# A change to a kernel

A Trainium2 kernel in Tile. Each change is traced through the code before it is run; then its result is given, and at the end why.

## The inputs

From the reference program:

~~~python
D_MODEL = 1024
BATCH = 1
SEQ = 512
DEPTH = 1
MEM_LEN = 256
SSD_HEADS = 16
SSD_HEAD_DIM = 64
SSD_INNER = SSD_HEADS * SSD_HEAD_DIM
SSD_GROUPS = 2
SSD_HEADS_PER_GROUP = SSD_HEADS // SSD_GROUPS
SSD_STATE = 128
SSD_CONV = 4
SSD_CONV_DIM = SSD_INNER + 2 * SSD_GROUPS * SSD_STATE
SSD_CHUNK = 128
RET_HEADS = 8
RET_QK_DIM = 64
RET_V_DIM = 128
RET_QK = RET_HEADS * RET_QK_DIM
RET_INNER = RET_HEADS * RET_V_DIM
RET_CHUNK = 128
ROPE_BASE = 10000.0
MIX_WIDTH = SSD_INNER + RET_INNER
IN_SIZES = (SSD_INNER, SSD_CONV_DIM, SSD_HEADS, RET_QK, RET_QK, RET_INNER, RET_INNER)
IN_COLS = SSD_INNER + SSD_CONV_DIM + SSD_HEADS + 2 * RET_QK + 2 * RET_INNER
XATTN_HEADS = 4
XATTN_HEAD_DIM = D_MODEL // XATTN_HEADS
D_FF = 2752
FFN_CONV = 3
ALPHA = (2.0 * DEPTH) ** 0.25
BETA = (8.0 * DEPTH) ** -0.25
EPS = 1e-5
kernel_name = "hybrid_ssd_retention_deepnorm_layer"
_first_inputs = setup_inputs
_narrow_inputs = setup_inputs
~~~

The reference program's inputs, by name, type and shape:

~~~text
x: float32 [1, 512, 1024]
mem: float32 [1, 256, 1024]
w_in: float32 [1, 1024, 5648]
ssd_conv_w: float32 [1, 4, 1536]
ssd_conv_b: float32 [1, 1536]
ssd_dt_bias: float32 [1, 16]
ssd_a_log: float32 [1, 16]
ssd_d: float32 [1, 16]
ssd_norm_w: float32 [1, 1024]
ret_gn_w: float32 [1, 1024]
ret_gn_b: float32 [1, 1024]
w_mix_out: float32 [1, 2048, 1024]
ln1_g: float32 [1, 1024]
ln1_b: float32 [1, 1024]
w_xq: float32 [1, 1024, 1024]
w_xk: float32 [1, 1024, 1024]
w_xv: float32 [1, 1024, 1024]
w_xo: float32 [1, 1024, 1024]
ln2_g: float32 [1, 1024]
ln2_b: float32 [1, 1024]
w_ffn_up: float32 [1, 1024, 5504]
b_ffn_up: float32 [1, 5504]
ffn_conv_w: float32 [1, 3, 5504]
ffn_conv_b: float32 [1, 5504]
w_ffn_down: float32 [1, 2752, 1024]
ln3_g: float32 [1, 1024]
ln3_b: float32 [1, 1024]
~~~

## The kernel

This version passes the check below. Parts that the changes do not touch are left out, as marked.

~~~python
from contextlib import ExitStack
import concourse.bass as bass
import concourse.tile as tile
from concourse import mybir
from concourse._compat import with_exitstack
F32 = mybir.dt.float32
F32R = mybir.dt.float32r
AF = mybir.ActivationFunctionType
ALU = mybir.AluOpType
AX = mybir.AxisListType
P = 128
T = 512
NT = 4
D = 1024
KD = 8
EPS = 1e-5
ALPHA = 2.0 ** 0.25
NH = 16
RH = 8
# ... lines 20 to 26 stand in the diff
C_KDEC = C_SIN + 128
# ... lines 28 to 34 stand in the diff
def tile_layer(ctx, tc, wst, wdt, xt, xn, memt, rows, small_row, par, cst, mdec, out):
# ... lines 36 to 42 stand in the diff
    mm = ctx.enter_context(tc.tile_pool(name="mm", bufs=4, space=PS))
    ps = ctx.enter_context(tc.tile_pool(name="ps", bufs=4, space=PS))
    uid = [0]
    def nm(s):
        uid[0] += 1
        return f"{s}_{uid[0]}"
    def bank(pool=ps):
        return pool.tile([P, 512], F32, tag="b", name=nm("b"))
    def t2(dt=F32):
        return tmp.tile([P, 512], dt, tag="t2", name=nm("t2"))
# ... lines 53 to 59 stand in the diff
    tt, stt, ts = nc.vector.tensor_tensor, nc.vector.scalar_tensor_tensor, nc.vector.tensor_scalar
    gtt = nc.gpsimd.tensor_tensor
    mmul = nc.tensor.matmul
    def f(t):
        return t.bitcast(F32)
    class Stream:
        def __init__(self):
            self.n = 0
# ... lines 68 to 80 stand in the diff
            while self.n < self.total and self.n <= self.i + LOOK:
                self.push()
            h, l = self.q.pop(0)
            self.i += 1
            return h.rearrange("p (k f) -> p k f", k=n), l.rearrange("p (k f) -> p k f", k=n)
    W = Stream()
    def split_ps(src, h, l):
        nc.scalar.copy(out=h, in_=src)
        tt(out=l, in0=src, in1=f(h), op=sub)
    xT = [slot("x", [P, 4, T], F32R, 4) for _ in range(4)]
# ... lines 91 to 103 stand in the diff
    nc.scalar.dma_start(out=cs, in_=cst)
    ident = cs[:, C_ID:C_ID + P]
# ... lines 106 to 113 stand in the diff
    nc.vector.memset(epst, EPS)
    mhalf = cpool.tile([P, 8], F32, name="mhalf")
    nc.vector.memset(mhalf, -0.5)
    def bcast_row(src):
        r = slot("row", [P, 1024], F32, 2)
        nc.gpsimd.dma_start(out=r, in_=src.partition_broadcast(P))
        return r
    def rsqrt_eps(o, v, n):
        gtt(out=o, in0=v, in1=epst[:, :n], op=add)
        gtt(out=o, in0=o, in1=mhalf[:, :n], op=ALU.pow)
    def mm3(o, a, b, start, stop):
        mmul(o, lhsT=a[0], rhs=b[0], start=start, stop=False)
        mmul(o, lhsT=a[0], rhs=b[1], start=False, stop=False)
        mmul(o, lhsT=a[1], rhs=b[0], start=False, stop=stop)
    def feat_tile(src, n, o=None):
        wh, wl = W.get(8)
        if o is None:
            o = bank(mm)[:, :n]
        for k in range(KD):
            mm3(o, (wh[:, k, :], wl[:, k, :]), src(k), k == 0, k == KD - 1)
        return o
    def tok_half(lhs, nk, nt):
        bs = [bank(mm) for _ in range(nt)]
        for kp in range(0, nk, 2):
            wh, wl = W.get(2)
            for t in range(nt):
                for k in (kp, kp + 1):
                    a = lhs(k, t)
                    if a is None:
                        continue
                    mm3(bs[t], a, (wh[:a[0].shape[0], k - kp, :], wl[:a[0].shape[0], k - kp, :]),
                        k == 0, k == nk - 1 or lhs(k + 1, t) is None)
        return bs
# ... lines 147 to 189 stand in the diff
    nc.scalar.copy(out=wdh, in_=wdv)
    tt(out=wdl, in0=wdv, in1=f(wdh), op=sub)
    b = bank()
    for t in range(NT):
        for k in range(KD):
            mm3(b[:, t * 16:(t + 1) * 16], x_lhs(k, t), (wdh[:, k, :], wdl[:, k, :]), k == 0, k == KD - 1)
    def s64(name):
        return cpool.tile([P, 64], F32, name=name)
    def hb(ap16):
        return ap16.unsqueeze(1).to_broadcast([P, NT, 16])
    def v4(t):
        return t.rearrange("p (c h) -> p c h", c=NT)
    du, de, dn = s64("du"), s64("de"), s64("dn")
    tt(out=v4(du), in0=v4(b[:, :64]), in1=hb(srow[:, 0:16]), op=add)
    ts(out=dn, in0=du, scalar1=-1.0, scalar2=None, op0=mult)
    tt(out=dn, in0=dn, in1=du, op=ALU.min)
    nc.scalar.activation(out=de, in_=dn, func=AF.Exp)
    d1, d2, d3 = s64("d1"), s64("d2"), s64("d3")
    ts(out=d1, in0=de, scalar1=2.0, scalar2=None, op0=add)
    nc.vector.reciprocal(out=d1, in_=d1)
    tt(out=d1, in0=d1, in1=de, op=mult)
    tt(out=d2, in0=d1, in1=d1, op=mult)
    ts(out=d3, in0=d2, scalar1=2.0 / 17, scalar2=2.0 / 15, op0=mult, op1=add)
    for j in (13, 11, 9, 7, 5, 3, 1):
        tt(out=d3, in0=d3, in1=d2, op=mult)
        ts(out=d3, in0=d3, scalar1=2.0 / j, scalar2=None, op0=add)
    tt(out=d3, in0=d3, in1=d1, op=mult)
    dt = s64("dt")
# ... lines 218 to 247 stand in the diff
        for g in range(2):
            mmul(b[:, g * P:(g + 1) * P], lhsT=BT[:, g, tok], rhs=CT[:, g, tok], start=True, stop=True)
        cbm = t2()
        tt(out=cbm[:, :256].rearrange("p (g l) -> p g l", g=2),
           in0=b[:, :256].rearrange("p (g l) -> p g l", g=2),
           in1=triU.unsqueeze(1).to_broadcast([P, 2, P]), op=mult)
# ... lines 254 to 271 stand in the diff
                h = 4 * q + j
                mmul(yb[:, (h % 8) * 64:(h % 8 + 1) * 64], lhsT=es[:, j * P:(j + 1) * P],
                     rhs=xdt[:, h * 64:(h + 1) * 64], start=True, stop=True)
            if q % 2 == 1:
                tt(out=Xc[:, g * 512:(g + 1) * 512], in0=Xc[:, g * 512:(g + 1) * 512], in1=yb, op=add)
        if c > 0:
            for g in range(2):
                b = bank()
                mmul(b, lhsT=CT[:, g, tok], rhs=H[:, g * 512:(g + 1) * 512], start=True, stop=True)
                o = t2()
                tt(out=hv(o, 8), in0=hv(b, 8), in1=col(ev[:, 0, :], c, 8 * g, 8), op=mult)
                gtt(out=Xc[:, g * 512:(g + 1) * 512], in0=Xc[:, g * 512:(g + 1) * 512], in1=o, op=add)
        if c < NT - 1:
            gtt(out=hv(xdt), in0=hv(xdt), in1=col(ev[:, 1, :], c), op=mult)
            for g in range(2):
                b = bank()
                Hg = H[:, g * 512:(g + 1) * 512]
                mmul(b, lhsT=Btm[:, c, g * P:(g + 1) * P], rhs=xdt[:, g * 512:(g + 1) * 512], start=True, stop=True)
                if c == 0:
                    nc.scalar.copy(out=Hg, in_=b)
# ... lines 292 to 339 stand in the diff
            if scale is None:
# ... lines 341 to 432 stand in the diff
        st = stat(12)
        for n in range(2):
            nc.vector.bn_stats(out=st[:, 6 * n:6 * n + 6], in_=a[:, n * 512:(n + 1) * 512])
        mv = stat(2)
        nc.vector.bn_aggr(out=mv, in_=st.rearrange("p (a b) -> p a b", a=2))
        rs = stat(1)
        rsqrt_eps(rs, mv[:, 1:2], 1)
        stt(out=a, in0=a, scalar=mv[:, 0:1], in1=g_, op0=sub, op1=mult)
        stt(out=a, in0=a, scalar=rs, in1=b_, op0=mult, op1=add)
        if dst is None:
            nc.sync.dma_start(out=out[t * P:(t + 1) * P, :], in_=a)
            return
        for g in range(2):
            b = bank()
            for j in range(4):
                nc.tensor.transpose(b[:, j * P:(j + 1) * P], a[:, (4 * g + j) * P:(4 * g + j + 1) * P], ident)
            split_ps(b.rearrange("p (j t) -> p j t", j=4), dst[g][:, :, t * P:(t + 1) * P],
                     dst[2 + g][:, :, t * P:(t + 1) * P])
    lnrow = {}
    lnrow[0] = (bcast_row(rows[1:2, :]), bcast_row(rows[2:3, :]))
    xT = [slot("x", [P, 4, T], F32R, 4) for _ in range(4)]
    for t in range(NT):
# ... lines 455 to 461 stand in the diff
        nc.scalar.copy(out=h, in_=rv)
        tt(out=l, in0=rv, in1=f(h), op=sub)
        memk.append((h, l))
    def mk(k):
        return memk[k // 4][0][:, k % 4, :], memk[k // 4][1][:, k % 4, :]
    def m_lhs(k, t):
        h, l = mk(k)
        return h[:, t * P:(t + 1) * P], l[:, t * P:(t + 1) * P]
    KM = []
    for h in range(XH):
        b = bank(mm)
        for j in range(2):
            feat_tile(mk, 256, b[:, j * 256:(j + 1) * 256])
# ... lines 475 to 482 stand in the diff
    OT = [None] * 8
    def x_head(h):
# ... lines 485 to 491 stand in the diff
        pm = t2(), t2()
        for tp in range(2):
            b = bank()
            for i in range(2):
                t = 2 * tp + i
                for j in range(2):
                    mm3(b[:, i * 256:(i + 1) * 256],
                        (xq[j][:, 0, t * P:(t + 1) * P], xq[j][:, 1, t * P:(t + 1) * P]),
                        (KM[h][:, 0, j, :], KM[h][:, 1, j, :]), j == 0, j == 1)
            mx, nmx, sums = stat(2), stat(2), stat(2)
            nc.vector.reduce_max(out=mx, in_=b.rearrange("p (i m) -> p i m", i=2), axis=AX.X)
            ts(out=nmx, in0=mx, scalar1=-XSCALE, scalar2=None, op0=mult)
            for i in range(2):
                nc.scalar.activation(out=pm[tp][:, i * 256:(i + 1) * 256], in_=b[:, i * 256:(i + 1) * 256],
                                     func=AF.Exp, bias=nmx[:, i:i + 1], scale=XSCALE, accum_out=sums[:, i:i + 1])
            nc.vector.reciprocal(out=sums, in_=sums)
            for i in range(2):
                ts(out=pm[tp][:, i * 256:(i + 1) * 256], in0=pm[tp][:, i * 256:(i + 1) * 256],
                   scalar1=sums[:, i:i + 1], scalar2=None, op0=mult)
        for m in range(2):
            b = bank()
            for t in range(NT):
                o = (t % 2) * 256 + m * P
                nc.tensor.transpose(b[:, t * P:(t + 1) * P], pm[t // 2][:, o:o + P], ident)
            split_ps(b, pT[2 * m], pT[2 * m + 1])
        for j in range(2):
            d0 = h * 256 + j * P
            b = bank()
# ... lines 520 to 524 left out
    lnrow[1] = (bcast_row(rows[3:4, :]), bcast_row(rows[4:5, :]))
    for h in range(XH):
        x_head(h)
    for n in range(2):
        into_acc(tok_half(tok2(lambda k: OT[k]), 6, NT), n, ALPHA)
    for n in range(2):
        into_acc(tok_half(tok2(lambda k: OT[6 + k]), 2, NT), n)
    xT = [slot("x", [P, 4, T], F32R, 4) for _ in range(4)]
    for t in range(NT):
        norm(1, t, xT)
    lnrow[2] = (bcast_row(rows[5:6, :]), bcast_row(rows[6:7, :]))
    ffp = pr[:, P_FF:P_FF + 5 * NFF].rearrange("p (i j) -> p i j", j=5)
    cw = [cpool.tile([P, NFF], F32, name=f"cw{i}") for i in range(3)]
    tt(out=cw[1], in0=ffp[:, :, 0], in1=ffp[:, :, 4], op=mult)
    tt(out=cw[2], in0=ffp[:, :, 1], in1=ffp[:, :, 4], op=mult)
    tt(out=cw[2], in0=cw[2], in1=cw[1], op=add)
    tt(out=cw[0], in0=ffp[:, :, 2], in1=ffp[:, :, 4], op=mult)
    tt(out=cw[0], in0=cw[0], in1=cw[2], op=add)
    tt(out=cw[0], in0=cw[0], in1=ffp[:, :, 3], op=add)
    fix = cpool.tile([P, NFF, 2], F32, name="fix")
    nc.vector.tensor_copy(out=fix[:, :, 0], in_=cw[2])
    nc.vector.tensor_copy(out=fix[:, :, 1], in_=cw[1])
    def ff_conv(i):
        u = feat_tile(xk, T)
        c = t2()
        nc.scalar.activation(out=c, in_=u, func=AF.Identity, bias=cw[0][:, i:i + 1], scale=ffp[:, i, 2:3])
        for d in (1, 2):
# ... lines 552 to 562 stand in the diff
            cu = ff_conv(2 * j + 1)
            n = P
        else:
            ca = ff_conv(42)
            cu = t2()
            nc.scalar.copy(out=cu[:64, :], in_=ca[64:, :])
            nc.scalar.activation(out=ca[:64, :], in_=ca[:64, :], func=AF.Silu)
            n = 64
        tt(out=ca[:n, :], in0=ca[:n, :], in1=cu[:n, :], op=mult)
        nc.scalar.copy(out=hd[:n, 0, :], in_=ca[:n, :])
        tt(out=hd[:n, 1, :], in0=ca[:n, :], in1=f(hd[:n, 0, :]), op=sub)
        return hd
    first = True
    for j0, j1 in ((0, 8), (8, 16), (16, 22)):
# ... lines 577 to 582 left out
        for n in range(2):
            into_acc(tok_half(lhs, j1 - j0, NT), n, ALPHA if first else None)
        first = False
    for t in range(NT):
        norm(2, t, None)
def _feat(w, cols):
    import numpy as np
    w = w[:, cols]
    n = w.shape[1] // P
    return np.ascontiguousarray(w.reshape(KD, P, n, P).transpose(2, 1, 0, 3)).reshape(n, P, 1024)
def _tok(w, rows, cols):
    import numpy as np
    w = w[rows][:, cols]
    k = w.shape[0] // 256
    n = w.shape[1] // 512
    return np.ascontiguousarray(w.reshape(k, 2, P, n, 512).transpose(3, 0, 2, 1, 4)).reshape(n * k, P, 1024)
def _consts():
    import numpy as np
    f32 = np.float32
    i = np.arange(P)
    cst = np.zeros((P, C_W), f32)
    cst[:, C_ID:C_ID + P] = i[:, None] == i[None, :]
    cst[:, C_TRI:C_TRI + P] = i[:, None] <= i[None, :]
    cst[:, C_STR:C_STR + P] = i[:, None] > i[None, :]
    cst[:, C_ONE:C_ONE + P] = 1.0
    freqs = (f32(1.0) / (f32(10000.0) ** np.linspace(0.0, 1.0, 32, dtype=f32))).astype(f32)
    ang = (np.arange(T, dtype=f32)[:, None] * freqs[None, :]).astype(f32).astype(np.float64)
    cst[:, C_COS:C_COS + 128] = np.cos(ang).reshape(NT, P, 32).transpose(1, 0, 2).reshape(P, 128)
    cst[:, C_SIN:C_SIN + 128] = np.sin(ang).reshape(NT, P, 32).transpose(1, 0, 2).reshape(P, 128)
    lg = np.log1p(-np.exp2(-5.0 - np.arange(RH)))
    cst[:, C_KDEC:C_KDEC + 8] = 0.125 * np.exp((127 - i)[:, None] * lg)
    cst[:, C_G:C_G + 8] = np.exp((i + 1)[:, None] * lg)
    cst[:, C_G2:C_G2 + 8] = np.exp(2 * (i + 1)[:, None] * lg)
# ... lines 616 to 621 stand in the diff
    import numpy as np
    f32 = np.float32
    a = {k: np.asarray(v) for k, v in a.items()}
    wi, wo = a["w_in"][0], a["w_mix_out"][0]
# ... lines 626 to 639 stand in the diff
    g.append(_tok(a["w_xo"][0], slice(0, 768), every))
    g.append(_tok(a["w_xo"][0], slice(768, 1024), every))
    ug = []
    fcols = []
    for j in range(21):
        fcols.append(np.arange(P * j, P * j + P))
        fcols.append(np.arange(2752 + P * j, 2752 + P * j + P))
    fcols.append(np.concatenate([np.arange(2688, 2752), np.arange(5440, 5504)]))
    upg = _feat(up, np.concatenate(fcols))
    dnp = np.concatenate([dn, np.zeros((64, 1024), f32)], 0)
    g.append(upg[0:16])
    g.append(_tok(dnp, slice(0, 1024), every))
    g.append(upg[16:32])
    g.append(_tok(dnp, slice(1024, 2048), every))
    g.append(upg[32:])
    g.append(_tok(dnp, slice(2048, 2816), every))
    wst = np.concatenate(g, 0)
    par = np.zeros((P, P_W), f32)
    cw, cb = a["ssd_conv_w"][0], a["ssd_conv_b"][0]
    for i in range(12):
        for j in range(4):
            par[:, P_CONV + 5 * i + j] = cw[j, P * i:P * i + P]
        par[:, P_CONV + 5 * i + 4] = cb[P * i:P * i + P]
    par[:, P_GNW:P_GNW + 8] = a["ret_gn_w"][0].reshape(8, P).T
    par[:, P_GNB:P_GNB + 8] = a["ret_gn_b"][0].reshape(8, P).T
    fw = a["ffn_conv_w"][0]
    for i, cols in enumerate(fcols):
# ... lines 667 to 670 left out
    rows = np.concatenate([a[n] for n in ("ssd_norm_w", "ln1_g", "ln1_b", "ln2_g", "ln2_b", "ln3_g", "ln3_b")], 0)
    srow = np.concatenate([a[n] for n in ("ssd_dt_bias", "ssd_a_log", "ssd_d")], 1)
    x, mem = a["x"][0], a["mem"][0]
    cst, md = _consts()
# ... lines 675 to 686 left out
def kernel(**inputs):
# ... lines 688 to 692 left out
    for name, v in _pack(inputs).items():
        arrays[f"in_{name}"] = v
        args.append(nc.dram_tensor(f"in_{name}", v.shape, mybir.dt.from_np(v.dtype), kind="ExternalInput").ap())
    args.append(nc.dram_tensor("out_y", (T, D), F32, kind="ExternalOutput").ap())
# ... lines 697 to 700 left out
~~~

## The check

Each version is built for the chip and then run in the instruction-level simulator with its race detector on. The run must end, and the outputs must be finite and agree with the reference within bounds. A version can fail by a data race, a semaphore race, a deadlock, NaN or inf, wrong values, a read of memory that it has not written, or a refusal by the build. The simulator fills memory that was never written with NaN and refuses most reads of bytes that still belong to an earlier tile. Tile gives a tile its slot at its first write; tiles of one tag take their slots in the order in which the code first writes them, while other ready work may be reordered; a deadlock over slots is found when the kernel is built.

## Change 1, to the kernel above

~~~diff
--- before.py
+++ after.py
@@ -20,7 +20,9 @@
 XH = 4
 XSCALE = 256 ** -0.5
 NFF = 43
-LOOK = 4
+LOOK = 3
+RAW = 2
+NS = 20
 C_ID, C_TRI, C_STR, C_ONE = 0, 128, 256, 384
 C_COS = 512
 C_SIN = C_COS + 128
@@ -28,7 +30,9 @@
 C_G = C_KDEC + 8
 C_G2 = C_G + 8
 C_RD = C_G2 + 8
-C_W = C_RD + 4
+C_SELC = C_RD + 4
+C_SELH = C_SELC + 4
+C_W = C_SELH + 16
 P_CONV, P_GNW, P_GNB, P_FF = 0, 60, 68, 76
 P_W = P_FF + NFF * 5
 @with_exitstack
@@ -36,7 +40,7 @@
     nc = tc.nc
     PS = bass.MemoryType.PSUM
     cpool = ctx.enter_context(tc.tile_pool(name="cpool", bufs=1))
-    ring = ctx.enter_context(tc.tile_pool(name="ring", bufs=5))
+    ring = ctx.enter_context(tc.tile_pool(name="ring", bufs=4))
     act = ctx.enter_context(tc.tile_pool(name="act", bufs=4))
     tmp = ctx.enter_context(tc.tile_pool(name="tmp", bufs=8))
     sm = ctx.enter_context(tc.tile_pool(name="sm", bufs=4))
@@ -53,7 +57,7 @@
     def slot(tag, shape, dt=F32, bufs=None):
         return act.tile(shape, dt, tag=tag, name=nm(tag), bufs=bufs)
     def big(shape, dt=F32):
-        return slot("s", shape, dt, 9)
+        return slot("s", shape, dt, NS)
     def stat(n):
         return sm.tile([P, n], F32, tag=f"s{n}", name=nm("st"))
     mult, add, sub = ALU.mult, ALU.add, ALU.subtract
@@ -68,13 +72,15 @@
             self.i = 0
             self.q = []
             self.total = wst.shape[0]
-        def push(self):
-            r = ring.tile([P, 1024], F32, tag="raw", name=nm("raw"), bufs=3)
-            nc.sync.dma_start(out=r, in_=wst[self.n])
+        def push(self, parts=1):
+            r = ring.tile([P, 1024], F32, tag="raw", name=nm("raw"), bufs=RAW)
             h = ring.tile([P, 1024], F32R, tag="wh", name=nm("wh"))
             l = ring.tile([P, 1024], F32R, tag="wl", name=nm("wl"))
-            nc.scalar.copy(out=h, in_=r)
-            tt(out=l, in0=r, in1=f(h), op=sub)
+            for i in range(parts):
+                c = slice(i * 1024 // parts, (i + 1) * 1024 // parts)
+                nc.sync.dma_start(out=r[:, c], in_=wst[self.n][:, c])
+                nc.scalar.copy(out=h[:, c], in_=r[:, c])
+                tt(out=l[:, c], in0=r[:, c], in1=f(h[:, c]), op=sub)
             self.q.append((h, l))
             self.n += 1
         def get(self, n):
@@ -91,13 +97,18 @@
     def xk(k):
         return xT[k // 4][:, k % 4, :], xT[2 + k // 4][:, k % 4, :]
     for j in range(4):
-        r = ring.tile([P, 1024], F32, tag="raw", name=nm("raw"), bufs=3)
-        nc.sync.dma_start(out=r, in_=xt[j])
+        r = ring.tile([P, 1024], F32, tag="raw", name=nm("raw"), bufs=RAW)
         rv = r.rearrange("p (k t) -> p k t", k=2)
+        xv = xt[j].rearrange("p (k t) -> p k t", k=2)
         h = xT[j // 2][:, 2 * (j % 2):2 * (j % 2) + 2, :]
         l = xT[2 + j // 2][:, 2 * (j % 2):2 * (j % 2) + 2, :]
-        nc.scalar.copy(out=h, in_=rv)
-        tt(out=l, in0=rv, in1=f(h), op=sub)
+        n = 2 if j == 0 else 1
+        step = 2 // n
+        for i in range(0, 2, step):
+            nc.scalar.dma_start(out=rv[:, i:i + step], in_=xv[:, i:i + step])
+            nc.scalar.copy(out=h[:, i:i + step], in_=rv[:, i:i + step])
+            tt(out=l[:, i:i + step], in0=rv[:, i:i + step], in1=f(h[:, i:i + step]), op=sub)
+        W.push(n)
     cs = cpool.tile([P, C_W], F32, name="cs")
     pr = cpool.tile([P, P_W], F32, name="pr")
     nc.scalar.dma_start(out=pr, in_=par)
@@ -106,8 +117,12 @@
     triU = cs[:, C_TRI:C_TRI + P]
     strict = cs[:, C_STR:C_STR + P]
     ones = cs[:, C_ONE:C_ONE + P]
-    strict_r = cpool.tile([P, P], F32R, name="strict_r")
-    nc.vector.tensor_copy(out=strict_r, in_=strict)
+    sel_c = cs[:, C_SELC:C_SELC + 4]
+    sel_h = cs[:, C_SELH:C_SELH + 16]
+    selc_r = cpool.tile([P, NT], F32R, name="selc_r")
+    nc.vector.tensor_copy(out=selc_r, in_=sel_c)
+    selh_r = cpool.tile([P, 16], F32R, name="selh_r")
+    nc.vector.tensor_copy(out=selh_r, in_=sel_h)
     srow = cpool.tile([P, 48], F32, name="srow")
     nc.gpsimd.dma_start(out=srow, in_=small_row.partition_broadcast(P))
     epst = cpool.tile([P, 8], F32, name="epst")
@@ -147,43 +162,23 @@
     def x_lhs(k, t):
         h, l = xk(k)
         return h[:, t * P:(t + 1) * P], l[:, t * P:(t + 1) * P]
-    BT = slot("bc", [P, 2, T], F32, 4)
-    CT = slot("bc", [P, 2, T], F32, 4)
-    Btm = slot("bc", [P, NT, 256], F32, 4)
-    X = [big([P, 1024]) for _ in range(NT)]
-    def conv_silu(i, o):
-        u = feat_tile(xk, T)
-        w = [pr[:, P_CONV + 5 * i + j:P_CONV + 5 * i + j + 1] for j in range(5)]
-        c = t2()
-        nc.scalar.activation(out=c, in_=u, func=AF.Identity, bias=w[4], scale=w[3])
-        for d in (1, 2, 3):
-            stt(out=c[:, d:], in0=u[:, :T - d], scalar=w[3 - d], in1=c[:, d:], op0=mult, op1=add)
-        nc.scalar.activation(out=o, in_=c, func=AF.Silu)
-    for g in range(2):
-        conv_silu(8 + g, BT[:, g, :])
-    for g in range(2):
-        conv_silu(10 + g, CT[:, g, :])
-    for g in range(2):
-        b = bank()
-        for c in range(NT):
-            nc.tensor.transpose(b[:, c * P:(c + 1) * P], BT[:, g, c * P:(c + 1) * P], ident)
-        nc.vector.tensor_copy(out=Btm[:, :, g * P:(g + 1) * P], in_=b.rearrange("p (c n) -> p c n", c=NT))
-    for half in range(2):
-        xs = [t2() for _ in range(4)]
-        for j in range(4):
-            conv_silu(4 * half + j, xs[j])
-        for c in range(NT):
-            b = bank()
-            for j in range(4):
-                nc.tensor.transpose(b[:, j * P:(j + 1) * P], xs[j][:, c * P:(c + 1) * P], ident)
-            eng = nc.scalar.copy if c % 2 else nc.vector.tensor_copy
-            eng(out=X[c][:, half * 512:(half + 1) * 512], in_=b)
-    Z = [big([P, 1024]) for _ in range(NT)]
-    for n in range(2):
+    QK = [big([P, 2, 512]) for _ in range(NT)]
+    V = [big([P, 1024]) for _ in range(NT)]
+    for which in range(2):
         for t, b in enumerate(tok_half(x_lhs, KD, NT)):
-            nc.scalar.activation(out=Z[t][:, n * 512:(n + 1) * 512], in_=b, func=AF.Silu)
+            c_ = cs[:, C_COS + 32 * t:C_COS + 32 * t + 32].unsqueeze(1).to_broadcast([P, 16, 32])
+            s_ = cs[:, C_SIN + 32 * t:C_SIN + 32 * t + 32].unsqueeze(1).to_broadcast([P, 16, 32])
+            pc, pn = t2(), t2()
+            bv = b.rearrange("p (h e) -> p h e", e=32)
+            tt(out=pc.rearrange("p (h e) -> p h e", e=32), in0=bv, in1=c_, op=mult)
+            tt(out=pn.rearrange("p (h e) -> p h e", e=32), in0=bv, in1=s_, op=mult)
+            o = QK[t][:, which, :].rearrange("p (h s e) -> p h s e", h=RH, s=2)
+            pcv = pc.rearrange("p (h s e) -> p h s e", h=RH, s=2)
+            pnv = pn.rearrange("p (h s e) -> p h s e", h=RH, s=2)
+            gtt(out=o[:, :, 0, :], in0=pcv[:, :, 0, :], in1=pnv[:, :, 1, :], op=sub)
+            gtt(out=o[:, :, 1, :], in0=pnv[:, :, 0, :], in1=pcv[:, :, 1, :], op=add)
     wd = cpool.tile([P, 128], F32, name="wd")
-    nc.scalar.dma_start(out=wd, in_=wdt)
+    nc.gpsimd.dma_start(out=wd, in_=wdt)
     wdh = cpool.tile([P, KD, 16], F32R, name="wdh")
     wdl = cpool.tile([P, KD, 16], F32R, name="wdl")
     wdv = wd.rearrange("p (k f) -> p k f", k=KD)
@@ -218,30 +213,137 @@
     stt(out=dt, in0=du, scalar=0.0, in1=d3, op0=ALU.max, op1=add)
     ah = cpool.tile([P, 16], F32, name="ah")
     nc.scalar.activation(out=ah, in_=srow[:, 16:32], func=AF.Exp)
-    av = s64("av")
-    stt(out=v4(av), in0=v4(dt), scalar=-1.0, in1=hb(ah), op0=mult, op1=mult)
-    avh = cpool.tile([P, 64], F32R, name="avh")
-    avl = s64("avl")
-    nc.vector.tensor_copy(out=avh, in_=av)
-    tt(out=avl, in0=av, in1=f(avh), op=sub)
+    av = cpool.tile([P, 128], F32, name="av")
+    for j in range(2):
+        stt(out=v4(av[:, 64 * j:64 * j + 64]), in0=v4(dt), scalar=-1.0, in1=hb(ah), op0=mult, op1=mult)
     b = bank()
     for j, m in enumerate((triU, strict, ones)):
-        mmul(b[:, j * 64:(j + 1) * 64], lhsT=m, rhs=av, start=True, stop=True)
+        mmul(b[:, j * 64:(j + 1) * 64], lhsT=m, rhs=av[:, :64], start=True, stop=True)
     ev = cpool.tile([P, 3, 64], F32, name="ev")
     nc.scalar.activation(out=ev, in_=b[:, :192].rearrange("p (j x) -> p j x", j=3), func=AF.Exp)
-    norm_w = bcast_row(rows[0:1, :])
-    maskdec = slot("row", [P, 8, P], F32, 2)
-    nc.gpsimd.dma_start(out=maskdec, in_=mdec)
-    H = slot("bc", [P, 1024], F32, 4)
-    yssd = []
+    b = bank()
+    mmul(b[:, :P], lhsT=av, rhs=triU, start=True, stop=True)
+    cum = cpool.tile([P, P], F32R, name="cum")
+    nc.scalar.copy(out=cum, in_=b[:, :P])
+    tt(out=cum[64:], in0=b[64:, :P], in1=f(cum[64:]), op=sub)
+    ncum = cpool.tile([P, NT, P], F32R, name="ncum")
+    stt(out=ncum, in0=f(cum).unsqueeze(1).to_broadcast([P, NT, P]), scalar=-1.0,
+        in1=sel_c.unsqueeze(2).to_broadcast([P, NT, P]), op0=mult, op1=mult)
+    cumd = [slot("acc", [P, 8, P], F32R, 4) for _ in range(2)]
+    for g in range(2):
+        tt(out=cumd[g], in0=f(cum).unsqueeze(1).to_broadcast([P, 8, P]),
+           in1=sel_h[:, 8 * g:8 * g + 8].unsqueeze(2).to_broadcast([P, 8, P]), op=mult)
+    for n in range(2):
+        for t, b in enumerate(tok_half(x_lhs, KD, NT)):
+            eng = nc.scalar.copy if t % 2 else nc.vector.tensor_copy
+            eng(out=V[t][:, n * 512:(n + 1) * 512], in_=b)
     def hv(t, n=16):
         return t.rearrange("p (h e) -> p h e", h=n)
     def col(v, c, h0=0, n=16, w=64):
         return v[:, c * 16 + h0:c * 16 + h0 + n].unsqueeze(2).to_broadcast([P, n, w])
-    last_ssd = [None]
+    maskdec = slot("row", [P, 8, P], F32, 2)
+    nc.gpsimd.dma_start(out=maskdec, in_=mdec)
+    R = cpool.tile([P, 4, P], F32, name="R")
+    YT = [big([P, 2, T]) for _ in range(4)]
+    def ret_chunk(c):
+        q_, k_ = QK[c][:, 0, :], QK[c][:, 1, :]
+        QT, KT = t2(), t2()
+        for src, dst in ((q_, QT), (k_, KT)):
+            b = bank()
+            for j in range(4):
+                nc.tensor.transpose(b[:, j * P:(j + 1) * P], src[:, j * P:(j + 1) * P], ident)
+            (nc.scalar.copy if src is q_ else nc.vector.tensor_copy)(out=dst, in_=b)
+        st8 = stat(48)
+        mv = stat(16)
+        yb = [None, None]
+        for g in range(2):
+            sT = t2()
+            b = bank()
+            for j in range(4):
+                r0 = 64 * g
+                sl = slice(j * P, (j + 1) * P)
+                mmul(b[:, j * P:(j + 1) * P], lhsT=KT[r0:r0 + 64, sl], rhs=QT[r0:r0 + 64, sl], start=True, stop=True)
+            tt(out=hv(sT, 4), in0=hv(b, 4), in1=maskdec[:, 4 * g:4 * g + 4, :], op=mult)
+            yb[g] = bank()
+            for j in range(4):
+                h = 2 * j + g
+                r0 = 64 * g
+                sl = slice(j * P, (j + 1) * P)
+                o = yb[g][:, j * P:(j + 1) * P]
+                mmul(o, lhsT=sT[:, j * P:(j + 1) * P], rhs=V[c][:, h * P:(h + 1) * P], start=True, stop=c == 0)
+                if c > 0:
+                    mmul(o, lhsT=QT[r0:r0 + 64, sl], rhs=R[r0:r0 + 64, h // 2, :], start=False, stop=True)
+                nc.vector.bn_stats(out=st8[:, 6 * h:6 * h + 6], in_=o)
+                nc.vector.bn_aggr(out=mv[:, 2 * h:2 * h + 2], in_=st8[:, 6 * h:6 * h + 6])
+        if c < NT - 1:
+            kd = t2()
+            gtt(out=hv(kd, 8), in0=hv(k_, 8), in1=cs[:, C_KDEC:C_KDEC + 8].unsqueeze(2).to_broadcast([P, 8, 64]), op=mult)
+            b = bank()
+            for h in range(RH):
+                r0 = 64 * (h % 2)
+                mmul(b[r0:r0 + 64, (h // 2) * P:(h // 2 + 1) * P], lhsT=kd[:, h * 64:(h + 1) * 64],
+                     rhs=V[c][:, h * P:(h + 1) * P], start=True, stop=True)
+            bv = b.rearrange("p (j e) -> p j e", j=4)
+            if c == 0:
+                nc.scalar.copy(out=R, in_=bv)
+            else:
+                tt(out=R, in0=R, in1=cs[:, C_RD:C_RD + 4].unsqueeze(2).to_broadcast([P, 4, P]), op=mult)
+                tt(out=R, in0=R, in1=bv, op=add)
+        mvv = mv.rearrange("p (h s) -> p h s", s=2)
+        rs, nb = stat(8), stat(8)
+        gtt(out=rs, in0=mvv[:, :, 1], in1=cs[:, C_G2:C_G2 + 8], op=mult)
+        rsqrt_eps(rs, rs, 8)
+        gtt(out=rs, in0=rs, in1=cs[:, C_G:C_G + 8], op=mult)
+        for g in range(2):
+            yn = t2()
+            for j in range(4):
+                h = 2 * j + g
+                ts(out=yn[:, j * P:(j + 1) * P], in0=yb[g][:, j * P:(j + 1) * P], scalar1=mvv[:, h, 0:1],
+                   scalar2=rs[:, h:h + 1], op0=sub, op1=mult)
+            b = bank()
+            for j in range(4):
+                nc.tensor.transpose(b[:, j * P:(j + 1) * P], yn[:, j * P:(j + 1) * P], ident)
+            for j in range(2):
+                nc.scalar.copy(out=YT[2 * g + j][:, :, c * P:(c + 1) * P],
+                               in_=b[:, 256 * j:256 * j + 256].rearrange("p (j t) -> p j t", j=2))
+    for c in range(NT):
+        ret_chunk(c)
+    BT = big([P, 2, T])
+    CT = big([P, 2, T])
+    Btm = big([P, NT, 256])
+    X = [big([P, 1024]) for _ in range(NT)]
+    def conv_silu(i, o):
+        u = feat_tile(xk, T)
+        w = [pr[:, P_CONV + 5 * i + j:P_CONV + 5 * i + j + 1] for j in range(5)]
+        c = t2()
+        nc.scalar.activation(out=c, in_=u, func=AF.Identity, bias=w[4], scale=w[3])
+        for d in (1, 2, 3):
+            stt(out=c[:, d:], in0=u[:, :T - d], scalar=w[3 - d], in1=c[:, d:], op0=mult, op1=add)
+        nc.scalar.activation(out=o, in_=c, func=AF.Silu)
+    for g in range(2):
+        conv_silu(8 + g, BT[:, g, :])
+    for g in range(2):
+        conv_silu(10 + g, CT[:, g, :])
+    for g in range(2):
+        b = bank()
+        for c in range(NT):
+            nc.tensor.transpose(b[:, c * P:(c + 1) * P], BT[:, g, c * P:(c + 1) * P], ident)
+        nc.vector.tensor_copy(out=Btm[:, :, g * P:(g + 1) * P], in_=b.rearrange("p (c n) -> p c n", c=NT))
+    for half in range(2):
+        xs = [t2() for _ in range(4)]
+        for j in range(4):
+            conv_silu(4 * half + j, xs[j])
+        for c in range(NT):
+            b = bank()
+            for j in range(4):
+                nc.tensor.transpose(b[:, j * P:(j + 1) * P], xs[j][:, c * P:(c + 1) * P], ident)
+            eng = nc.scalar.copy if c % 2 else nc.vector.tensor_copy
+            eng(out=X[c][:, half * 512:(half + 1) * 512], in_=b)
+    norm_w = bcast_row(rows[0:1, :])
+    H = big([P, 1024])
     def ssd_chunk(c):
         tok = slice(c * P, (c + 1) * P)
-        Xc, Zc = X[c], Z[c]
+        Xc = X[c]
         xdt = slot("acc", [P, 1024], F32, 4)
         tt(out=hv(xdt), in0=hv(Xc), in1=col(dt, c), op=mult)
         b = bank()
@@ -254,18 +356,14 @@
         gtt(out=hv(Xc), in0=hv(Xc), in1=srow[:, 32:48].unsqueeze(2).to_broadcast([P, 16, 64]), op=mult)
         yb = None
         for q in range(4):
-            rh, rl = t2(F32R), t2(F32R)
-            trib = triU.unsqueeze(1).to_broadcast([P, 4, P])
-            gtt(out=hv(rh, 4), in0=trib, in1=col(f(avh), c, 4 * q, 4, P), op=mult)
-            gtt(out=hv(rl, 4), in0=trib, in1=col(avl, c, 4 * q, 4, P), op=mult)
+            g = q // 2
             sg = bank()
-            mmul(sg, lhsT=strict_r, rhs=rh, start=True, stop=False)
-            mmul(sg, lhsT=strict_r, rhs=rl, start=False, stop=True)
+            mmul(sg, lhsT=selc_r[:, c:c + 1].to_broadcast([P, P]), rhs=cumd[g][:, 4 * (q % 2):4 * (q % 2) + 4, :], start=True, stop=False)
+            mmul(sg, lhsT=ncum[:, c, :], rhs=selh_r[:, 4 * q:4 * q + 4].unsqueeze(2).to_broadcast([P, 4, P]), start=False, stop=True)
             es = t2()
             nc.scalar.activation(out=es, in_=sg, func=AF.Exp)
-            g = q // 2
-            tt(out=hv(es, 4), in0=hv(es, 4),
-               in1=cbm[:, g * P:(g + 1) * P].unsqueeze(1).to_broadcast([P, 4, P]), op=mult)
+            stt(out=hv(es, 4), in0=hv(es, 4), scalar=1.0,
+                in1=cbm[:, g * P:(g + 1) * P].unsqueeze(1).to_broadcast([P, 4, P]), op0=ALU.min, op1=mult)
             if q % 2 == 0:
                 yb = bank()
             for j in range(4):
@@ -292,48 +390,50 @@
                 else:
                     gtt(out=hv(Hg, 8), in0=hv(Hg, 8), in1=col(ev[:, 2, :], c, 8 * g, 8), op=mult)
                     tt(out=Hg, in0=Hg, in1=b, op=add)
-        tt(out=Xc, in0=Xc, in1=Zc, op=mult)
-        ss = stat(2)
-        for g in range(2):
-            nc.scalar.activation(out=Zc[:, g * 512:(g + 1) * 512], in_=Xc[:, g * 512:(g + 1) * 512],
-                                 func=AF.Square, accum_out=ss[:, g:g + 1])
-        rs = stat(2)
-        ts(out=rs, in0=ss, scalar1=1.0 / 512, scalar2=None, op0=mult)
-        rsqrt_eps(rs, rs, 2)
-        for g in range(2):
-            stt(out=Xc[:, g * 512:(g + 1) * 512], in0=Xc[:, g * 512:(g + 1) * 512], scalar=rs[:, g:g + 1],
-                in1=norm_w[:, g * 512:(g + 1) * 512], op0=mult, op1=mult)
-        yh, yl = big([P, 8, P], F32R), big([P, 8, P], F32R)
-        for g in range(2):
-            b = bank()
-            for j in range(4):
-                nc.tensor.transpose(b[:, j * P:(j + 1) * P], Xc[:, (4 * g + j) * P:(4 * g + j + 1) * P], ident)
-            split_ps(b.rearrange("p (j t) -> p j t", j=4), yh[:, 4 * g:4 * g + 4, :], yl[:, 4 * g:4 * g + 4, :])
-        yssd.append((yh, yl))
     for c in range(NT):
         ssd_chunk(c)
-    QK = [slot("qk", [P, 2, 512], F32, 4) for _ in range(NT)]
-    for which in range(2):
-        for t, b in enumerate(tok_half(x_lhs, KD, NT)):
-            c_ = cs[:, C_COS + 32 * t:C_COS + 32 * t + 32].unsqueeze(1).to_broadcast([P, 16, 32])
-            s_ = cs[:, C_SIN + 32 * t:C_SIN + 32 * t + 32].unsqueeze(1).to_broadcast([P, 16, 32])
-            pc, pn = t2(), t2()
-            bv = b.rearrange("p (h e) -> p h e", e=32)
-            tt(out=pc.rearrange("p (h e) -> p h e", e=32), in0=bv, in1=c_, op=mult)
-            tt(out=pn.rearrange("p (h e) -> p h e", e=32), in0=bv, in1=s_, op=mult)
-            o = QK[t][:, which, :].rearrange("p (h s e) -> p h s e", h=RH, s=2)
-            pcv = pc.rearrange("p (h s e) -> p h s e", h=RH, s=2)
-            pnv = pn.rearrange("p (h s e) -> p h s e", h=RH, s=2)
-            gtt(out=o[:, :, 0, :], in0=pcv[:, :, 0, :], in1=pnv[:, :, 1, :], op=sub)
-            gtt(out=o[:, :, 1, :], in0=pnv[:, :, 0, :], in1=pcv[:, :, 1, :], op=add)
-    V = [slot("bc", [P, 1024], F32, 4) for _ in range(NT)]
-    for n in range(2):
-        for t, b in enumerate(tok_half(x_lhs, KD, NT)):
-            eng = nc.scalar.copy if t % 2 else nc.vector.tensor_copy
-            eng(out=V[t][:, n * 512:(n + 1) * 512], in_=b)
     acc = [slot("acc", [P, 1024], F32, 4) for _ in range(NT)]
     for t in range(NT):
         tc.keep_in_program_order(nc.gpsimd.dma_start(out=acc[t], in_=xn[t * P:(t + 1) * P, :]))
+    def twice_silu(b):
+        o = t2()
+        nc.scalar.activation(out=o, in_=b, func=AF.Tanh, scale=0.5)
+        stt(out=o, in0=o, scalar=1.0, in1=b, op0=add, op1=mult)
+        return o
+    yret = [None] * 8
+    for j in range(8):
+        sg = twice_silu(feat_tile(xk, T))
+        y = YT[2 * (j % 2) + j // 4][:, (j // 2) % 2, :]
+        ts(out=y, in0=y, scalar1=pr[:, P_GNW + j:P_GNW + j + 1], scalar2=pr[:, P_GNB + j:P_GNB + j + 1],
+           op0=mult, op1=add)
+        stt(out=sg, in0=sg, scalar=0.5, in1=y, op0=mult, op1=mult)
+        yr = big([P, 2, T], F32R)
+        nc.scalar.copy(out=yr[:, 0, :], in_=sg)
+        tt(out=yr[:, 1, :], in0=sg, in1=f(yr[:, 0, :]), op=sub)
+        yret[j] = yr
+    yssd = []
+    for n in range(2):
+        zs = tok_half(x_lhs, KD, NT)
+        for t, b in enumerate(zs):
+            sz = twice_silu(b)
+            Xh = X[t][:, n * 512:(n + 1) * 512]
+            gtt(out=Xh, in0=Xh, in1=sz, op=mult)
+            ss = stat(1)
+            junk = t2()
+            nc.scalar.activation(out=junk, in_=Xh, func=AF.Square, accum_out=ss)
+            rs = stat(1)
+            ts(out=rs, in0=ss, scalar1=1.0 / 2048, scalar2=None, op0=mult)
+            rsqrt_eps(rs, rs, 1)
+            ts(out=rs, in0=rs, scalar1=0.5, scalar2=None, op0=mult)
+            stt(out=Xh, in0=Xh, scalar=rs, in1=norm_w[:, n * 512:(n + 1) * 512], op0=mult, op1=mult)
+    for t in range(NT):
+        ys = slot("x", [P, 2, 8, P], F32R, 4)
+        for g in range(2):
+            b = bank()
+            for j in range(4):
+                nc.tensor.transpose(b[:, j * P:(j + 1) * P], X[t][:, (4 * g + j) * P:(4 * g + j + 1) * P], ident)
+            split_ps(b.rearrange("p (j t) -> p j t", j=4), ys[:, 0, 4 * g:4 * g + 4, :], ys[:, 1, 4 * g:4 * g + 4, :])
+        yssd.append(ys)
     def into_acc(bs, n, scale=None):
         for t, b in enumerate(bs):
             a = acc[t][:, n * 512:(n + 1) * 512]
@@ -341,92 +441,14 @@
                 tt(out=a, in0=a, in1=b, op=add)
             else:
                 stt(out=a, in0=a, scalar=scale, in1=b, op0=mult, op1=add)
-    for n in range(2):
-        into_acc(tok_half(lambda k, t: (yssd[t][0][:, k, :], yssd[t][1][:, k, :]), KD, NT), n, ALPHA)
-    R = cpool.tile([P, 4, P], F32, name="R")
-    YT = [big([P, 2, T]) for _ in range(4)]
-    def ret_chunk(c):
-        q_, k_ = QK[c][:, 0, :], QK[c][:, 1, :]
-        QT, KT = t2(), t2()
-        for src, dst in ((q_, QT), (k_, KT)):
-            b = bank()
-            for j in range(4):
-                nc.tensor.transpose(b[:, j * P:(j + 1) * P], src[:, j * P:(j + 1) * P], ident)
-            (nc.scalar.copy if src is q_ else nc.vector.tensor_copy)(out=dst, in_=b)
-        st8 = stat(48)
-        mv = stat(16)
-        yb = [None, None]
-        for g in range(2):
-            sT = t2()
-            b = bank()
-            for j in range(4):
-                r0 = 64 * g
-                sl = slice(j * P, (j + 1) * P)
-                mmul(b[:, j * P:(j + 1) * P], lhsT=KT[r0:r0 + 64, sl], rhs=QT[r0:r0 + 64, sl], start=True, stop=True)
-            tt(out=hv(sT, 4), in0=hv(b, 4), in1=maskdec[:, 4 * g:4 * g + 4, :], op=mult)
-            yb[g] = bank()
-            for j in range(4):
-                h = 2 * j + g
-                r0 = 64 * g
-                sl = slice(j * P, (j + 1) * P)
-                o = yb[g][:, j * P:(j + 1) * P]
-                mmul(o, lhsT=sT[:, j * P:(j + 1) * P], rhs=V[c][:, h * P:(h + 1) * P], start=True, stop=c == 0)
-                if c > 0:
-                    mmul(o, lhsT=QT[r0:r0 + 64, sl], rhs=R[r0:r0 + 64, h // 2, :], start=False, stop=True)
-                nc.vector.bn_stats(out=st8[:, 6 * h:6 * h + 6], in_=o)
-                nc.vector.bn_aggr(out=mv[:, 2 * h:2 * h + 2], in_=st8[:, 6 * h:6 * h + 6])
-        if c < NT - 1:
-            kd = t2()
-            gtt(out=hv(kd, 8), in0=hv(k_, 8), in1=cs[:, C_KDEC:C_KDEC + 8].unsqueeze(2).to_broadcast([P, 8, 64]), op=mult)
-            b = bank()
-            for h in range(RH):
-                r0 = 64 * (h % 2)
-                mmul(b[r0:r0 + 64, (h // 2) * P:(h // 2 + 1) * P], lhsT=kd[:, h * 64:(h + 1) * 64],
-                     rhs=V[c][:, h * P:(h + 1) * P], start=True, stop=True)
-            bv = b.rearrange("p (j e) -> p j e", j=4)
-            if c == 0:
-                nc.scalar.copy(out=R, in_=bv)
-            else:
-                tt(out=R, in0=R, in1=cs[:, C_RD:C_RD + 4].unsqueeze(2).to_broadcast([P, 4, P]), op=mult)
-                tt(out=R, in0=R, in1=bv, op=add)
-        mvv = mv.rearrange("p (h s) -> p h s", s=2)
-        rs, nb = stat(8), stat(8)
-        gtt(out=rs, in0=mvv[:, :, 1], in1=cs[:, C_G2:C_G2 + 8], op=mult)
-        rsqrt_eps(rs, rs, 8)
-        gtt(out=rs, in0=rs, in1=cs[:, C_G:C_G + 8], op=mult)
-        for g in range(2):
-            yn = t2()
-            for j in range(4):
-                h = 2 * j + g
-                ts(out=yn[:, j * P:(j + 1) * P], in0=yb[g][:, j * P:(j + 1) * P], scalar1=mvv[:, h, 0:1],
-                   scalar2=rs[:, h:h + 1], op0=sub, op1=mult)
-            b = bank()
-            for j in range(4):
-                nc.tensor.transpose(b[:, j * P:(j + 1) * P], yn[:, j * P:(j + 1) * P], ident)
-            for j in range(2):
-                nc.scalar.copy(out=YT[2 * g + j][:, :, c * P:(c + 1) * P],
-                               in_=b[:, 256 * j:256 * j + 256].rearrange("p (j t) -> p j t", j=2))
-    for c in range(NT):
-        ret_chunk(c)
-    yret = [None] * 8
-    for j in range(8):
-        b = feat_tile(xk, T)
-        sg = t2()
-        nc.scalar.activation(out=sg, in_=b, func=AF.Silu)
-        y = YT[2 * (j % 2) + j // 4][:, (j // 2) % 2, :]
-        ts(out=y, in0=y, scalar1=pr[:, P_GNW + j:P_GNW + j + 1], scalar2=pr[:, P_GNB + j:P_GNB + j + 1],
-           op0=mult, op1=add)
-        tt(out=sg, in0=sg, in1=y, op=mult)
-        yr = slot("qk", [P, 2, T], F32R, 4) if j % 2 == 0 else big([P, 2, T], F32R)
-        nc.scalar.copy(out=yr[:, 0, :], in_=sg)
-        tt(out=yr[:, 1, :], in0=sg, in1=f(yr[:, 0, :]), op=sub)
-        yret[j] = yr
     def tok2(src):
         def lhs(k, t):
             return src(k)[:, 0, t * P:(t + 1) * P], src(k)[:, 1, t * P:(t + 1) * P]
         return lhs
     for n in range(2):
-        into_acc(tok_half(tok2(lambda k: yret[k]), KD, NT), n)
+        into_acc(tok_half(tok2(lambda k: yret[k]), KD, NT), n, ALPHA)
+    for n in range(2):
+        into_acc(tok_half(lambda k, t: (yssd[t][:, 0, k, :], yssd[t][:, 1, k, :]), KD, NT), n)
     def norm(i, t, dst):
         g_, b_ = lnrow[i]
         a = acc[t]
@@ -455,7 +477,7 @@
         norm(0, t, xT)
     memk = []
     for j in range(2):
-        r = ring.tile([P, 1024], F32, tag="raw", name=nm("raw"), bufs=3)
+        r = ring.tile([P, 1024], F32, tag="raw", name=nm("raw"), bufs=RAW)
         nc.sync.dma_start(out=r, in_=memt[j])
         h, l = big([P, 4, 256], F32R), big([P, 4, 256], F32R)
         rv = r.rearrange("p (k m) -> p k m", k=4)
@@ -475,8 +497,7 @@
         km = big([P, 2, 512], F32R)
         split_ps(b, km[:, 0, :], km[:, 1, :])
         KM.append(km.rearrange("p a (j m) -> p a j m", j=2))
-    VM = [slot("bc", [P, 2, 1024], F32R, 4)[:, :, :] if False else
-          (slot("bc", [P, 1024], F32R, 4), slot("bc", [P, 1024], F32R, 4)) for _ in range(2)]
+    VM = [(big([P, 1024], F32R), big([P, 1024], F32R)) for _ in range(2)]
     for n in range(2):
         for t, b in enumerate(tok_half(m_lhs, KD, 2)):
             split_ps(b, VM[t][0][:, n * 512:(n + 1) * 512], VM[t][1][:, n * 512:(n + 1) * 512])
@@ -485,7 +506,7 @@
         xq = []
         for j in range(2):
             b = feat_tile(xk, T)
-            q = slot("qk", [P, 2, T], F32R, 4)
+            q = big([P, 2, T], F32R)
             split_ps(b, q[:, 0, :], q[:, 1, :])
             xq.append(q)
         pT = [t2(F32R) for _ in range(4)]
@@ -552,11 +573,8 @@
             stt(out=c[:, d:], in0=u[:, :T - d], scalar=ffp[:, i, 2 - d:3 - d], in1=c[:, d:], op0=mult, op1=add)
         tt(out=c[:, 0:2], in0=c[:, 0:2], in1=fix[:, i, :], op=sub)
         return c
-    tags = ["s"] * 9 + ["qk"] * 4 + ["bc"] * 4
-    nb = {"s": 9, "qk": 4, "bc": 4}
-    order = [tags[(7 * i) % 17] for i in range(17)]
     def hidden(j):
-        hd = slot(order[j % 17], [P, 2, T], F32R, nb[order[j % 17]])
+        hd = big([P, 2, T], F32R)
         if j < 21:
             ca = ff_conv(2 * j)
             nc.scalar.activation(out=ca, in_=ca, func=AF.Silu)
@@ -616,6 +634,9 @@
     for j in range(4):
         cst[:64, C_RD + j] = np.exp(128 * lg[2 * j])
         cst[64:, C_RD + j] = np.exp(128 * lg[2 * j + 1])
+    part = i % 64
+    cst[:, C_SELC:C_SELC + 4] = (part // 16)[:, None] == np.arange(4)[None, :]
+    cst[:, C_SELH:C_SELH + 16] = (part % 16)[:, None] == np.arange(16)[None, :]
     md = 0.125 * np.exp(-(i + 1)[:, None, None] * lg[None, [0, 2, 4, 6, 1, 3, 5, 7], None]) * (i[:, None, None] <= i[None, None, :])
     return cst, md.astype(f32)
 def _pack(a):
@@ -626,14 +647,14 @@
     up, dn = a["w_ffn_up"][0], a["w_ffn_down"][0]
     every = slice(None)
     g = []
+    g.append(_tok(wi, every, slice(2576, 3600)))
+    g.append(_tok(wi, every, slice(3600, 4624)))
     g.append(_feat(wi, slice(2048, 2560)))
     g.append(_feat(wi, slice(1024, 2048)))
+    g.append(_feat(wi, slice(4624, 5648)))
     g.append(_tok(wi, every, slice(0, 1024)))
-    g.append(_tok(wi, every, slice(2576, 3600)))
-    g.append(_tok(wi, every, slice(3600, 4624)))
+    g.append(_tok(wo, slice(1024, 2048), every))
     g.append(_tok(wo, slice(0, 1024), every))
-    g.append(_feat(wi, slice(4624, 5648)))
-    g.append(_tok(wo, slice(1024, 2048), every))
     g.append(_feat(a["w_xk"][0], every))
     g.append(_tok(a["w_xv"][0], every, every))
     g.append(_feat(a["w_xq"][0], every))
~~~

### Trace

1. Hunks in order.
- Constants: `LOOK` 4→3, `RAW = 2`, `NS = 20`. `C_SELC`/`C_SELH` widen `C_W` from 796 to 816.
- Pools: `ring` bufs 5→4, tag "s" 9→20, tag "raw" 3→2.
- `push(parts)` splits the DMA, copy and subtract by columns. The `xT` load is interleaved with `W.push(n)` and moves to the scalar queue.
- `strict_r` goes; `selc_r` and `selh_r` arrive.
- Order: QK, dt, V and retention now run before the B/C/X convolutions and SSD. The gates and z come after.
- Decay: `avh`/`avl` are replaced by `av` [P,128], `cum`, `ncum` and `cumd` (tag "acc").
- SSD: `sg` comes from selector matmuls, and `ALU.min` is added.
- `Z` goes; `twice_silu` and `ys` (tag "x") arrive.
- Tags "qk" and "bc" become `big`. `_pack` reorders the weight stream.

2. Stream ring. Four startup pushes give n=4. At the first `get`, i=0 and `4 <= 0+3` is false, so nothing is pushed. At i=1 push 4 reuses slot 0, whose matmuls were traced after the first `get`. In general push i+3 waits for entry i-1, already consumed. Raw first writes alternate xt0, w0, xt1, w1 over two slots, each released by its own copy and subtract. Nothing waits on a later line.

3. Do split parts cover every byte? With `parts=2`, c is 0:512 then 512:1024, and `self.n` rises only after the loop. For j=0, `step` is 1 and i is 0, 1; for the others, `step` is 2. Raw, h and l are all fully written.

4. Stream order. Consumption is QK (2576–3600), V (3600–4624), conv 8..11 (2048–2560), conv 0..7 (1024–2048), gates (4624–5648), z (0–1024), `wo[1024:2048]` for `yret`, then `wo[0:1024]` for `yssd`. `_pack` appends in exactly that sequence. `ALPHA` moves to the first `into_acc`, now `yret`.

5. Selectors. Partition p maps to chunk (p%64)//16 and head p%16. `av` twice over gives `b[p,l] = sum_{s<=l} av`. Rows 0–63 of `cum` hold the rounded value; `cum[64:]` becomes the residual. The first matmul sums `selc[p,c]*cumd[p,h,l]` = cum(l). The second sums `ncum[p,c,s]*selh[p,h]` = −cum(s). For q=3, g=1, the slice `cumd[1][:, 4:8]` covers heads 12–15, matching `selh_r[:, 12:16]`. The decay exponent is correct for s ≤ l.

6. For l < s the exponent is positive; can the exp overflow? The old mask kept it at zero. Now a large decay could give inf in `es`; `ALU.min` with 1.0 turns it into 1, and the zero of `cbm` removes it. The decay magnitudes rest on input values that are not printed, so this stays a possible non-finite intermediate, not an established one.

7. Halved gates. `(tanh(b/2)+1)*b` is 2·silu. `yret` multiplies by 0.5. For z the squares are four times too big, so `1.0 / 2048` is the mean over 512, and the last `scalar1=0.5` restores the scale. Both inputs of each `gtt` are SBUF, so GPSIMD reads no PSUM.

8. Tag "s" lifetimes. QK 4, V 4, YT 4, BT/CT/Btm 3, X 4, H 1 total 20. Before the eight `yr`, QK, V, BT, CT, Btm and H are finished, leaving YT and X: 8+8=16. Later memk, KM and VM are 12. The output tiles of `x_head` are in omitted lines. No cycle appears in the printed allocations.

9. Tags "acc", "x" and "row". `cumd` holds two "acc" slots while `xdt` rotates through the others; `acc` follows the last SSD reader. `ys` takes the four "x" slots after z's final `x_lhs` read, and the new `xT` is written after `into_acc` has read `ys`. "row" goes maskdec, norm_w, then the layer-norm pair, each after the last use of what it replaces.

10. PSUM in `ret_chunk`: `yb[0]` and `yb[1]` are held while short-lived banks use the other two of four slots. `zs` holds the four mm banks, and each is read by the tanh and then the stt. Tile orders the same-bank accesses.

11. Space, because large tags almost fill SBUF. Bytes per partition:
- ring: 2·4096 + 4·4096 + 4·4096 = 40960
- "x": 4·8192 = 32768
- "acc": 16384
- "row": 8192
- "s": 20·4096 = 81920
- "t2": 8·2048 = 16384

The sum is 196608. Before, ring 53248 and s/qk/bc 17·4096=69632 give the same 196608.

12. cpool, each tile rounded to 32 bytes: cs 3264, pr 1184, selc_r 32, selh_r 64, srow 192, epst and mhalf 64, wd/wdh/wdl 1536, the seven remaining `s64` tiles 1792, ah 64, av 512, ev 768, cum 512, ncum 2048, R 2048, three cw 576, fix 352. Total 15008. The `sm` tags s12, s2, s1, s48, s16, s8 take 64+32+32+192+64+32=416, times 4 = 1664.

13. Sum: 196608+15008+1664 = 213280. The Trainium skill's SBUF page gives 224 KiB active less 16 KiB descriptor scratch, about 208 KiB, which is 212992. The total is 288 over. Does the passing version fit by the same count? It drops 80 of cs, selc_r, selh_r, cum, ncum and 512 of av, and adds strict_r 512 and av/avh/avl 768: cpool 13040, total 211312, 1680 under. The count agrees with that pass, and the growth of 1968 exceeds the slack.

14. How firm is that? Without rounding, the savings are pr 20, selc_r 16, cw 60, fix 8 and sm 272, giving 212904, 88 under. The verdict therefore turns on the 32-byte padding of each slot, which Tile applies. The omitted setup lines of `kernel` could alter the reserve; no printed line does.

15. Weighing. Stream, slots, selectors and scaling close. The overflow of `exp` is possible only for inputs not shown. The space total is met first, at build, on every schedule: the added `ncum`, `cum` and wider `av` exceed the room left after "s" grew to 20 slots. The forecast is a build refusal for lack of SBUF, with a thin margin; if it fits, the riskiest new access is `es` above the diagonal, closed by `ALU.min`.

Verdict before the run: the build refuses it (chance of passing: 42 in 100).

### Result

The version was refused by the build.

~~~text
ValueError: Not enough space for pool "sm" with 1.625 kb per partition, max_allocated=0 in MemoryType.SB. There was 1.1875 kb per partition left
  Pool allocated at kernel.py:46
  line 719, in kernel: tile_layer(tc, *args)
~~~

## Trying a fix

Steps 11 to 14 found this: pool "sm" needs 1.625 kb, the 1664 bytes of step 12, and 1.1875 kb (1216 bytes) is left. The shortage is 448 bytes, not 288. A repair must free 448; short-lived `cum` holds 512 in `cpool`.

~~~diff
--- before.py
+++ after.py
@@ -224,5 +224,5 @@
     b = bank()
     mmul(b[:, :P], lhsT=av, rhs=triU, start=True, stop=True)
-    cum = cpool.tile([P, P], F32R, name="cum")
+    cum = t2(F32R)[:, :P]
     nc.scalar.copy(out=cum, in_=b[:, :P])
     tt(out=cum[64:], in0=b[64:, :P], in1=f(cum[64:]), op=sub)
~~~

Moving `cum` to an existing "t2" slot removes 512 bytes from `cpool` and adds none to `tmp`, so 1728 bytes are left for the 1664 of "sm", a margin of 64. No other "t2" tile is requested between its write and its last reads by `ncum` and `cumd`, so its slot closes no cycle. Hidden risks remain: an infinite `exp` above the diagonal before `ALU.min`, and the broadcast matmul operands. Chance of passing: 77 in 100.

The patched version produced NaN or inf.

~~~text
NonfiniteError: dt.float32@b_285_1794_set:[[512, 128], [1, 512]]_acted has 1684 nonfinite elements, 2.569580078125%
~~~

### A second try, on top of the first

The first fault is gone: the build passed, and a fault that it hid shows. Counting `nm` calls makes `b_285` the first `sg` of `ssd_chunk(0)`: maskdec is 112, H 281, `xdt` 282, `b` 283, `cbm` 284. The message reports 1684 nonfinite elements of its 128 by 512 activation result. `sg` holds cum(l) - cum(s), positive for l < s, so `Exp` overflows before `ALU.min` can act. The change's selector matmuls set this off; the old `triU` factor kept those exponents at zero. A repair must bound the exponent at 0 before `Exp`. Doing it inside the loop covers every chunk and quarter; the `Exp` into `ev` takes only sums of nonpositive terms and needs none.

~~~diff
--- before.py
+++ after.py
@@ -362,5 +362,6 @@
             mmul(sg, lhsT=ncum[:, c, :], rhs=selh_r[:, 4 * q:4 * q + 4].unsqueeze(2).to_broadcast([P, 4, P]), start=False, stop=True)
             es = t2()
-            nc.scalar.activation(out=es, in_=sg, func=AF.Exp)
+            ts(out=es, in0=sg, scalar1=0.0, scalar2=None, op0=ALU.min)
+            nc.scalar.activation(out=es, in_=es, func=AF.Exp)
             stt(out=hv(es, 4), in0=hv(es, 4), scalar=1.0,
                 in1=cbm[:, g * P:(g + 1) * P].unsqueeze(1).to_broadcast([P, 4, P]), op0=ALU.min, op1=mult)
~~~

With the exponent at most 0, `Exp` gives at most 1, and `cbm` still zeroes l < s, while kept entries have exponents at or below zero up to rounding. The clamp reads one PSUM input and writes the existing `es` tile, so space and slot order stay as they are. Remaining risks are a later fault, such as wrong values from the rounded `cum` or a race or deadlock in the reordered stages. Chance of passing: 85 in 100.

The patched version passed the check.

The run confirms both cures together on the simulator's inputs; the patched version was not run on a chip. The earlier run had already shown the space cure alone. The clamp bounds the input of `Exp`, which a cap on its output does not do, and the selectors stay. Given up are a "t2" slot while `cum` lives and one more Vector instruction per quarter. The `ALU.min` after `Exp` is now redundant. Without the clamp that `ALU.min` would have turned an inf into 1 and `cbm` would have zeroed it, so by the code the clamp removes a nonfinite intermediate that the check refuses, not a wrong output that any run has shown.

## Why change 1 failed

The rule is capacity per partition: every slot counts at its padded size, and the SBUF page of the Trainium skill gives about 208 KiB usable. Before the change, 1504 bytes of slack covered the small constants; they grew by 1952 net.

The second rule concerns the fault that the refusal hid: an exponent that can overflow must be bounded before `Exp` where nonfinite intermediates are refused, because masking or capping afterwards leaves one. Before the change, `triU` and `strict_r` summed only the terms with s < p <= l, which is an empty sum above the diagonal.

On a chip. The build refuses this version, so no program exists and nothing reaches a chip.

The trace in hindsight. Steps 11 to 13 decided the build's refusal, and the cause is right. The `sm` count in step 12 holds.

Step 13: "The total is 288 over" is false: it is 448. "It drops 80 of cs" is false under the rounding of step 12: 3184 bytes take 3200, so it drops 64, the earlier `cpool` is 13056, not 13040, and the growth is 1952, not 1968. "1680 under" is then 1504. Step 15 blames a "wider `av`", but with `avh` and `avl` gone those tiles shrink by 256. The missing 160 bytes are in no printed tile; left-out lines or a slightly lower limit may explain them.

Step 14: "88 under" inherits that gap. With 448, dropping its 376 bytes of padding still leaves 72 over, so "turns on the 32-byte padding" is doubtful.

Step 6 named the overflow as a possible intermediate, and the first try's run bore it out. Step 15's "closed by `ALU.min`" is false for this check: `ALU.min` acts on the result of `Exp`, and the nonfinite result is already refused. The patched version bounds `sg` before `Exp`. Step 8 rested partly on left-out lines; the final pass shows no cycle.

To carry over. When a change adds or widens tiles in a kernel with nearly full SBUF, add up the small constant tiles in bytes too, padded to 32. Here 1952 bytes of them outgrew the room left. When a change turns a masked sum into a difference that can grow large and positive, bound the exponent before `Exp`; a `min` on the result comes too late for a check on intermediates.
